# A change to a kernel

A Trainium2 kernel in Tile. Each change is traced through the code before it is run; then its result is given, and at the end why.

## The inputs

From the reference program:

~~~python
D_MODEL = 1024
BATCH = 1
SEQ = 1024
DEPTH = 2
HEAD_DIM = 64
N_HEADS = D_MODEL // HEAD_DIM
HEADS_A = 3 * N_HEADS // 8
HEADS_B = N_HEADS // 4
KV_HEADS_B = HEADS_B // 2
HEADS_C = N_HEADS - HEADS_A - HEADS_B
DILATED_PAIRS = ((128, 1), (512, 4), (2048, 16))
WINDOW_B = 128
MLSTM_CHUNK = 64
CONV_WIDTH = 5
FORGET_BIAS_LO = 3.0
FORGET_BIAS_HI = 6.0
N_BUCKETS = 32
REL_MAX_DIST = 1024
D_FF = -(-8 * D_MODEL // (3 * 256)) * 256
PLE_DIM = 256
EPS = 1e-6
NEG = -1e30
COL_SIZES = (HEADS_A * HEAD_DIM,) * 3 + (HEADS_B * HEAD_DIM, KV_HEADS_B * HEAD_DIM, KV_HEADS_B * HEAD_DIM) + (HEADS_C * HEAD_DIM,) * 4 + (4 * HEADS_C,)
D_IN = sum(COL_SIZES)
kernel_name = "hybrid_dilated_swa_mlstm_encoder"
_drawn_inputs = setup_inputs
def setup_inputs(seed: int = 0) -> dict:
    key = jax.random.key(seed)
    ks = jax.random.split(key, 16)
    f32 = jnp.float32
    def nrm(k, shape, s):
        return jax.random.normal(k, shape, f32) * s
    fb = jnp.linspace(FORGET_BIAS_LO, FORGET_BIAS_HI, HEADS_C, dtype=f32)
    zb = jnp.zeros((HEADS_C,), f32)
    return {
        'x': nrm(ks[0], (BATCH, SEQ, D_MODEL), 1.0),
        'p': nrm(ks[1], (DEPTH, BATCH, SEQ, PLE_DIM), 1.0),
        'rel_bias': nrm(ks[2], (N_BUCKETS, HEADS_A + HEADS_B), 0.2),
        'attn_norm': 1.0 + nrm(ks[3], (DEPTH, D_MODEL), 0.05),
        'w_in': nrm(ks[4], (DEPTH, D_MODEL, D_IN), D_MODEL ** -0.5),
        'qk_conv': nrm(ks[5], (DEPTH, CONV_WIDTH, 2 * HEADS_C * HEAD_DIM), CONV_WIDTH ** -0.5),
        'gate_bias': jnp.concatenate([zb, fb, zb, fb])[None] + nrm(ks[6], (DEPTH, 4 * HEADS_C), 0.1),
        'sink_logits': nrm(ks[7], (DEPTH, HEADS_B), 0.5),
        'mlstm_norm': 1.0 + nrm(ks[8], (DEPTH, HEADS_C * HEAD_DIM), 0.05),
        'w_out': nrm(ks[9], (DEPTH, D_MODEL, D_MODEL), D_MODEL ** -0.5),
        'ffn_norm': 1.0 + nrm(ks[10], (DEPTH, D_MODEL), 0.05),
        'w_up': nrm(ks[11], (DEPTH, D_MODEL, 2 * D_FF), D_MODEL ** -0.5),
        'w_down': nrm(ks[12], (DEPTH, D_FF, D_MODEL), D_FF ** -0.5),
        'ple_proj': nrm(ks[13], (DEPTH, PLE_DIM, D_MODEL), PLE_DIM ** -0.5),
        'ple_gate': nrm(ks[14], (DEPTH, D_MODEL, D_MODEL), D_MODEL ** -0.5),
        'final_norm': 1.0 + nrm(ks[15], (D_MODEL,), 0.05),
    }
def setup_inputs(seed=0):
    import zlib
    import numpy as np
    out = dict(_drawn_inputs(seed))
    spreads = {}
    factors = {'sink_logits': 64.0, 'rel_bias': 2.682}
    for name, (base, spread) in spreads.items():
        noise = np.random.default_rng([zlib.crc32(name.encode()), seed]).standard_normal(out[name].shape)
        drawn = base * np.exp(spread * noise) if base else spread * noise
        out[name] = __import__('jax').numpy.asarray(drawn.astype(out[name].dtype))
    for name, factor in factors.items():
        out[name] = (out[name] * factor).astype(out[name].dtype)
    return out
~~~

## The kernel

This version passes the check below. Parts that the changes do not touch are left out, as marked.

~~~python
import math
from contextlib import ExitStack
import numpy as np
import concourse.bass as bass
import concourse.tile as tile
from concourse import bacc as _bacc
from concourse import mybir
from concourse._compat import with_exitstack
from concourse.bass_utils import run_bass_kernel_spmd
from concourse.masks import make_identity
F32 = mybir.dt.float32
F32R = mybir.dt.float32r
AF = mybir.ActivationFunctionType
OP = mybir.AluOpType
AX = mybir.AxisListType
PSUM = bass.MemoryType.PSUM
DRAM = bass.MemoryType.DRAM
P = 128
S = 1024
D = 1024
DEPTH = 2
HD = 64
HA, HB, HC = 6, 4, 6
DFF = 2816
NFF = DFF // P
PLE = 256
NB = 32
EPS = 1e-6
NEG = -1e30
KT = D // P
NCH = S // P
GROUPS = ((64, 1, 1), (64, 4, 1), (128, 8, 2), (128, 1, 1))
FFN_CHUNKS = (8, 6, 6, 2)
NHEAD = 2
TAGS = {'pd': 'a', 'pn': 'a', 'psc': 'a', 'ppt': 'a', 'po': 'a', 'pk': 'a', 'pl': 'a', 'pss': 'a', 'psi': 'a', 'pso': 'a', 'pgc': 'a', 'a': 5, 's': 1}
NLATE = 2
NIN = 26
def ap_of(base, dims, offset):
    return bass.AP(base.tensor, base.offset + offset, dims)
def mix(*streams):
    live = [[0.0, i, g, rate] for i, (g, rate) in enumerate(streams)]
    now = 0.0
    while live:
        for s in sorted(live, key=lambda e: e[:2]):
            try:
                cost = next(s[2])
            except StopIteration:
                live.remove(s)
                break
            if cost is not None:
                now = max(now, s[0])
                s[0] += cost * s[3]
                break
            s[0] = max(s[0], now)
        else:
            raise RuntimeError("every stream waits for another")
def drain(g):
    for _ in g:
        pass
class Trunk:
    def __init__(self, ctx, tc, t):
        self.tc, self.nc, self.t = tc, tc.nc, t
        self.pinned = False
        self.tags = None
        ent = ctx.enter_context
        self.const = ent(tc.tile_pool(name="const", bufs=1))
        self.big = ent(tc.tile_pool(name="big", bufs=16))
        self.rhs = ent(tc.tile_pool(name="rhs", bufs=32))
        self.sm = ent(tc.tile_pool(name="sm", bufs=2))
        self.dram = ent(tc.tile_pool(name="dram", bufs=1, space=DRAM))
        self.att = None
        self.n = 0
        self.jobs = []
        self.njob = 0
        self.idma = 0
        self.isplit = 0
        self.wslot = self.slot
        self.beside = False
        self.weng = None
        self.spare = []
        self.ahead = 1
        self.raw = {}
        self.hl = {}
    def nm(self, s):
        self.n += 1
        return f"{s}{self.n}"
    def slot(self, s, dt=F32):
        return self.big.tile([P, S], dt, tag="s4", name=self.nm(s))
    def aslot(self, s, dt=F32):
        return self.att.tile([P, S], dt, tag="a4", name=self.nm(s), bufs=7)
    def half(self, s, dt=F32):
        return self.sm.tile([P, 512], dt, tag="s2", name=self.nm(s), bufs=10)
    def bank(self, s, tag="a"):
        if tag == "a" and self.tags:
            tag = self.tags.get(s, "s")
        return self.ps.tile([P, 512], F32, tag=tag, name=self.nm(s), bufs=(self.tags or {}).get(tag, 6 if tag == "a" else 2))
    def pairs(self, n, s, pool=None):
        pool = pool or self.rhs
        return [[tuple(pool.tile([P, 512], F32R, tag="hl", name=self.nm(s)) for _ in range(2)) for _ in range(2)]
                for _ in range(n)]
    def split(self, pair, src, cs=slice(0, 512), eng=None):
        nc = self.nc
        hi, lo = pair
        self.pin(nc.scalar.copy(hi[:, cs], src))
        self.pin((eng or nc.vector).tensor_tensor(lo[:, cs], src, hi.bitcast(F32)[:, cs], OP.subtract))
    def pin(self, ins):
        if self.pinned:
            self.tc.keep_in_program_order(ins)
    def plan(self, shape, *srcs):
        self.jobs.append((shape, srcs))
    def load(self, j):
        nc = self.nc
        while self.idma < len(self.jobs):
            shape, srcs = self.jobs[self.idma]
            if self.idma > j + (self.ahead if len(srcs) == 1 else 1):
                break
            n = math.prod(shape)
            ws = []
            for src in srcs:
                w = self.slot("wr")
                dst = w[:, :n]
                if len(shape) == 2:
                    dst = dst.rearrange("p (f c) -> p f c", f=shape[0])
                nc.sync.dma_start(dst, src)
                ws.append(w)
            self.raw[self.idma] = ws, n
            self.idma += 1
    def fetch(self, j, further=1):
        self.load(j)
        while self.isplit < len(self.jobs) and self.isplit <= j + further:
            if len(self.jobs[self.isplit][1]) > 1:
                break
            (w,), n = self.raw.pop(self.isplit)
            hl = self.wslot("wh", F32R), self.wslot("wl", F32R)
            self.split(hl, w[:, :n], slice(0, n), self.weng)
            self.hl[self.isplit] = hl
            self.isplit += 1
    def factors(self, j, skip=0):
        nc = self.nc
        self.load(j)
        (a, b), _ = self.raw.pop(j)
        self.isplit = j + 1
        ops = self.hl[j] = []
        lo, hi = slice(0, 512), slice(512, 1024)
        def put(src):
            w = self.slot("wf", F32R)
            ops.append((w[:, lo], w[:, hi]))
            self.split(ops[-1], src)
        for cs in (lo, hi)[skip:]:
            put(a[:, cs])
            yield
        s1, s2 = (self.fs.tile([P, 512], F32, tag="s", name=self.nm("s")) for _ in range(2))
        nc.gpsimd.tensor_tensor(s1, b[:, lo], b[:, hi], OP.add)
        nc.gpsimd.tensor_tensor(s2, s1, a[:, lo], OP.subtract)
        put(s2)
        yield
        put(s1)
        yield
        nc.gpsimd.tensor_tensor(s2, a[:, hi], s2, OP.subtract)
        put(s2)
        yield
        nc.gpsimd.tensor_tensor(s1, a[:, lo], b[:, lo], OP.subtract)
        put(s1)
        yield
        put(b[:, hi])
    def take(self, further=1):
        j = self.njob
        self.njob += 1
        self.fetch(j, further)
        return self.hl.pop(j)
    def product(self, hl, rhs, hf, ps, c0=0):
        nc = self.nc
        hi, lo = hl
        n = len(rhs)
        for k, r in enumerate(rhs):
            rh, rl = r[hf]
            ks = slice(c0 + k * P, c0 + k * P + P)
            nc.tensor.matmul(ps, hi[:, ks], rh, start=k == 0, stop=False)
            nc.tensor.matmul(ps, hi[:, ks], rl, start=False, stop=False)
            nc.tensor.matmul(ps, lo[:, ks], rh, start=False, stop=k == n - 1)
            if k < n - 1:
                yield 650.0
    def dense(self, rhs, halves, *evacs, after=(), tag="d"):
        hls = [self.take(int(e is evacs[-1] and len(evacs) == 1)) for e in evacs]
        steps, late = iter(after), []
        for hf in halves:
            for i, evac in enumerate(evacs):
                ps = self.bank("pd", "a" if self.r and after and (hf or i > 1) else tag)
                yield from self.product(hls[i], rhs, hf, ps)
                late.append((evac, hf, slice(hf * 512, hf * 512 + 512), ps))
                for step in next(steps, ()):
                    step()
                if not self.r or self.r[hf]:
                    for e, *args in late:
                        e(*args)
                    late.clear()
                yield 650.0
    def setup(self):
        nc, t, c = self.nc, self.t, self.const
        self.ident = c.tile([P, P], F32, name="ident")
        make_identity(nc, self.ident)
        one = self.half("one")[:, 0:P]
        nc.vector.memset(one, 1.0)
        self.ones = c.tile([P, P], F32R, name="ones")
        nc.vector.tensor_copy(self.ones, one)
        self.eps = c.tile([P, 1], F32, name="eps")
        nc.vector.memset(self.eps, EPS)
    def settings(self):
        nc, t, c = self.nc, self.t, self.const
        self.convw = c.tile([P, DEPTH, 6, 5], F32, name="convw")
        nc.sync.dma_start(self.convw, t["convw"])
        self.mnorm = c.tile([P, DEPTH, 3], F32, name="mnorm")
        nc.sync.dma_start(self.mnorm, t["mnorm"])
        nc.vector.tensor_scalar(self.mnorm, self.mnorm, 0.5, None, OP.mult)
        self.gbias = c.tile([64, DEPTH, 2], F32, name="gbias")
        nc.sync.dma_start(self.gbias, t["gbias"])
        self.sink = c.tile([P, DEPTH * HB], F32, name="sink")
        nc.sync.dma_start(self.sink, ap_of(t["sink"], [[0, P], [1, DEPTH * HB]], 0))
        self.nsink = c.tile([P, DEPTH * HB], F32, name="nsink")
        nc.vector.tensor_scalar(self.nsink, self.sink, -1.0, None, OP.mult)
    def tables(self):
        nc, t = self.nc, self.t
        n = 4 * (HA + HB)
        self.vecd = self.dram.tile([4, HA + HB, 512], F32, name="vecd")
        self.vrep = self.dram.tile([4, HA + HB, P, 512], F32, name="vrep")
        tb = self.att.tile([P, 3, 512], F32, tag="va", name=self.nm("tb"), bufs=2)
        rb, oh, mk = (tb[:, i] for i in range(3))
        tr = self.aslot("tr", F32R)
        ohr, rbr = tr[:, 0:512], tr[:, 512:]
        nc.sync.dma_start(oh, t["onehot"])
        nc.gpsimd.memset(rb[:, :n], 0.0)
        for g in range(4):
            nc.sync.dma_start(rb[g * NB : g * NB + NB, g * (HA + HB) : (g + 1) * (HA + HB)], t["rel_bias"])
        nc.sync.dma_start(mk[:n], t["bandmask"])
        nc.gpsimd.tensor_copy(ohr, oh)
        nc.vector.tensor_copy(rbr[:, :n], rb[:, :n])
        nc.vector.tensor_tensor(rbr[:, n : 2 * n], rb[:, :n], rbr[:, :n].bitcast(F32), OP.subtract)
        ps = self.bank("pv")
        for i in range(2):
            nc.tensor.matmul(ps[:n], rbr[:, i * n : i * n + n], ohr, start=i == 0, stop=i == 1)
        nc.vector.tensor_tensor(mk[:n], ps[:n], mk[:n], OP.add)
        nc.sync.dma_start(self.vecd.rearrange("g h c -> (g h) c"), mk[:n])
    def copies(self):
        nc = self.nc
        for g in range(4):
            h0, nh = (HA, HB) if g == 3 else (0, HA)
            nc.sync.dma_start(self.vrep[g, h0 : h0 + nh], ap_of(self.vecd, [[512, nh], [0, P], [1, 512]], (g * (HA + HB) + h0) * 512))
    def scratch(self):
        self.xd = self.dram.tile([KT, P, S], F32, name="xd")
        self.ud = self.dram.tile([3, S, HA * 66], F32, name="ud")
        self.yd = self.dram.tile([S, (HA + HC) * HD], F32, name="yd")
        self.sgd = self.dram.tile([3, P, S], F32, name="sgd")
        self.gd = self.dram.tile([NFF, P, S], F32, name="gd")
        self.md = self.dram.tile([64, S], F32, name="md")
        self.ad = self.dram.tile([64, NCH], F32, name="ad")
    def toeplitz(self, dst, g, h0, nh, width, shift, rows):
        src = ap_of(self.vrep, [[511, rows], [P * 512, nh], [1, width]], (g * (HA + HB) + h0) * P * 512 + shift)
        self.nc.sync.dma_start(dst, src)
    def squares(self, acc, xs, k):
        nc = self.nc
        a = acc[k % 2]
        if k < 2:
            nc.scalar.activation(a, xs, AF.Square)
        else:
            sq = self.half("sq")
            nc.scalar.activation(sq, xs, AF.Square)
            (nc.gpsimd if k in (2, 4) else nc.vector).tensor_tensor(a, a, sq, OP.add)
    def rsqrt(self, r, v, t, scale):
        nc = self.nc
        nc.scalar.activation(r, v, AF.Ln, scale=scale, bias=self.eps)
        nc.vector.tensor_scalar(t, v, -0.5 * scale, -0.5 * EPS, OP.mult, OP.add)
        nc.scalar.activation(r, r, AF.Exp, scale=-0.5)
        nc.vector.tensor_tensor(t, t, r, OP.mult)
        nc.vector.tensor_tensor(t, t, r, OP.mult)
        nc.vector.scalar_tensor_tensor(r, t, 1.5, r, OP.add, OP.mult)
    def logs(self):
        self.tc.keep_in_program_order(self.nc.scalar.preload_act_table_set("natural_log_exp_and_others"))
    def rstd(self, acc):
        nc = self.nc
        ps = self.bank("pn")
        for i, a in enumerate(acc):
            hl = self.half("ah", F32R), self.half("al", F32R)
            self.split(hl, a)
            nc.tensor.matmul(ps, self.ones, hl[0], start=i == 0, stop=False)
            nc.tensor.matmul(ps, self.ones, hl[1], start=False, stop=i == 1)
        r, t = self.half("rs"), self.half("rt")
        self.rsqrt(r, ps, t, 1.0 / D)
        return r
    def normalise(self, x, gi, acc, h, hf):
        return lambda: self.normed(x, gi, self.rstd(acc), h, hf)
    def normed(self, x, gi, r, h, hf):
        nc = self.nc
        cs = slice(hf * 512, hf * 512 + 512)
        for k in range(KT):
            y = self.half("ny")
            h[k][hf] = tuple(self.rhs.tile([P, 512], F32R, tag="hl", name=self.nm("h")) for _ in range(2))
            hi, lo = h[k][hf]
            nc.vector.scalar_tensor_tensor(y, x[k][:, cs], self.g[:, gi, k : k + 1], r, OP.mult, OP.mult)
            nc.scalar.copy(hi, y)
            if k % 2:
                nc.gpsimd.tensor_tensor(lo, y, hi.bitcast(F32), OP.subtract)
            else:
                nc.vector.tensor_tensor(lo, y, hi.bitcast(F32), OP.subtract)
    def ev_copy(self, dst, scale=None):
        nc = self.nc
        def f(hf, cs, ps):
            if self.r and self.beside:
                nc.scalar.copy(dst[:, cs], ps)
                nc.gpsimd.tensor_tensor(dst[:, cs], dst[:, cs], self.r[hf], OP.mult)
            elif self.r:
                nc.vector.scalar_tensor_tensor(dst[:, cs], ps, scale or 1.0, self.r[hf], OP.mult, OP.mult)
            elif scale is None:
                nc.scalar.copy(dst[:, cs], ps)
            else:
                nc.scalar.activation(dst[:, cs], ps, AF.Copy, scale=scale)
        return f
    def ev_parts(self, n, tls):
        def f(hf, cs, ps):
            s = 0.125 if n == "q" else 1.0
            if self.r:
                y = self.spare.pop() if self.spare else self.half("qk")
                self.nc.vector.scalar_tensor_tensor(y, ps, s, self.r[hf], OP.mult, OP.mult)
                ps, s = y, 1.0
            self.parts(n, tls, cs, ps, s)
        return f
    def parts(self, n, tls, cs, src, s=1.0):
        nc = self.nc
        heads = (slice(0, 64), slice(64, 128))
        for e, own in enumerate(heads):
            other = heads[1 - e]
            nc.scalar.activation(tls[e][own, cs], src[own], AF.Copy, scale=s)
            hi = tls[e][own, cs].bitcast(F32)
            lo = tls[2][own, cs] if n == "q" else tls[e][other, cs]
            if s == 1.0:
                nc.vector.tensor_tensor(lo, src[own], hi, OP.subtract)
            else:
                nc.vector.scalar_tensor_tensor(lo, src[own], s, hi, OP.mult, OP.subtract)
            if n == "q":
                nc.scalar.activation(tls[e][other, cs], src[own], AF.Copy, scale=s)
    def tokens(self, tl, g, T):
        if g == 0:
            return tl[:, T * P : T * P + P]
        if g == 1:
            return tl.rearrange("p (n r) -> p r n", r=4)[:, T // 2, (T % 2) * P : (T % 2) * P + P]
        return tl.rearrange("p (n r) -> p r n", r=8)[:, T, :]
    def values(self, vt, g, dst):
        nc = self.nc
        for i in range(2):
            ps = self.bank("pvt")
            for j in range(4):
                nc.tensor.transpose(ps[:, j * P : j * P + P], self.tokens(vt, g, 4 * i + j), self.ident)
            src = ps.rearrange("p (t h d) -> p t h d", t=4, h=2)
            if i:
                nc.scalar.copy(dst[:, 4:8, :, 0:64], src)
            else:
                nc.vector.tensor_copy(dst[:, 0:4, :, 0:64], src)
    def pipe(self, units, stages, lag):
        n = len(units)
        for i in range(n + lag[-1]):
            for s in range(len(stages) - 1, -1, -1):
                u = i - lag[s]
                if 0 <= u < n:
                    r = stages[s](units[u])
                    while r is None:
                        yield None
                        r = stages[s](units[u])
                    yield r
    def group_a(self, z):
        nc = self.nc
        units = [(p, g, T) for p in range(3) for g in range(3) for T in range(NCH)]
        st = {}
        def begin(p):
            va = self.att.tile([P, 3, NCH, 2, 65], F32, tag="va", name=self.nm("va"), bufs=2)
            nc.gpsimd.memset(va[:, :, :, :, 64:65], 1.0)
            vt = z.pop(("v", p))
            for g in range(3):
                self.values(vt, g, va[:, g])
            del vt
            b0, b1 = self.aslot("b"), self.aslot("b")
            self.toeplitz(b0[:, 0:512].rearrange("p (h w) -> p h w", h=2), 0, 2 * p, 2, 256, 191, P)
            bw = b0[:, 512:768].rearrange("p (h w) -> p h w", h=2)
            self.toeplitz(bw[0:64], 0, 2 * p, 2, P, 191, 64)
            self.toeplitz(bw[64:128], 0, 2 * p, 2, P, 255, 64)
            self.toeplitz(b0[:, 768:1024].rearrange("p (h w) -> p h w", h=2), 2, 2 * p, 2, P, 255, P)
            self.toeplitz(b1[:, :768].rearrange("p (h w) -> p h w", h=2), 1, 2 * p, 2, 384, 127, P)
            st["b", p], st["v", p] = (b0, b1), va
        def bias(p, g, T, e):
            b0, b1 = st["b", p]
            if g == 0:
                return b0[:, 512 + e * P : 640 + e * P] if T == 7 else b0[:, e * 256 : e * 256 + 256]
            if g == 1:
                o = e * 384 + (0 if T % 2 else P)
                return b1[:, o : o + 256]
            return b0[:, 768 + e * P : 896 + e * P]
        def score(u):
            p, g, T = u
            cost = 0.0
            if g == 0 and T == 0:
                if ("k", p) not in z:
                    return None
# ... lines 401 to 403 left out
            us = self.sm.tile([P, 2, 66], F32, tag="us", name=self.nm("us"), bufs=6)
            wide = P if g == 2 or (g == 0 and T == 7) else 256
            pss = [self.bank("psc") for _ in range(2)]
            for i in range(2):
                for e in range(2):
                    hp = slice(e * 64, e * 64 + 64) if i else slice(0, P)
                    qt, kt = q[2 if i else e][hp], k[e][hp]
                    o = pss[e][:, :wide]
                    fl = dict(start=i == 0, stop=i == 1)
                    if g == 0 and T == 7:
                        nc.tensor.matmul(o[0:64], qt[:, 960:1024], kt[:, 896:1024], **fl)
                        nc.tensor.matmul(o[64:128], qt[:, 0:64].bitcast(F32), kt[:, 0:128].bitcast(F32), **fl)
# ... lines 416 to 423 left out
            for e in range(2):
                w = slice(e * wide, e * wide + wide)
                nm = us[:, e, 65:66]
                nc.vector.tensor_tensor_reduce(pr[:, w], pss[e][:, :wide], bias(p, g, T, e), -1.0, 3e38, OP.add, OP.min, nm)
                nc.scalar.activation(pr[:, w], pr[:, w], AF.Exp, bias=nm, scale=-1.0)
            st[u] = (pr, wide, us)
            if g == 2 and T == NCH - 1:
                z.pop(("q", p)), z.pop(("k", p)), st.pop(("b", p))
            return cost + 3.4 * wide
        def flip(u):
            pr, wide, us = st[u]
            pt = self.bank("ppt")
            n = 2 * wide
            for b in range(n // P):
                nc.tensor.transpose(pt[:, b * P : b * P + P], pr[:, b * P : b * P + P], self.ident)
            pT = self.half("pT")
            nc.scalar.copy(pT[:, :wide], pt[:, :wide])
            nc.vector.tensor_copy(pT[:, wide:n], pt[:, wide:n])
            st[u] = (pT, wide, us)
            return 109.0 * (n // P)
        def weigh(u):
            p, g, T = u
            pT, wide, us = st.pop(u)
            va = st["v", p][:, g]
            po = self.bank("po")
            for e in range(2):
                o = po[:, e * 65 : e * 65 + 65]
                w0 = e * wide
                if g == 0 and T == 7:
                    nc.tensor.matmul(o[0:64], pT[:, w0 : w0 + 64], va[:, 7, e, :], start=True, stop=True)
                    nc.tensor.matmul(o[64:128], pT[:, w0 + 64 : w0 + 128], va[:, 0, e, :], start=True, stop=True)
                elif g == 2:
                    nc.tensor.matmul(o, pT[:, w0 : w0 + P], va[:, T, e, :], start=True, stop=True)
                else:
                    t0 = T if g == 0 else (T // 2) * 2
                    nc.tensor.matmul(o, pT[:, w0 : w0 + P], va[:, t0, e, :], start=True, stop=False)
                    nc.tensor.matmul(o, pT[:, w0 + P : w0 + 256], va[:, t0 + 1, e, :], start=False, stop=True)
            nc.vector.tensor_copy(us[:, :, 0:65], po[:, :130].rearrange("p (e d) -> p e d", e=2))
            flat = us.rearrange("p e d -> p (e d)")
            ud = self.ud[g][:, p * 132 : p * 132 + 132]
            if g == 0 and T < 7:
                nc.sync.dma_start(ud[64 + T * P : 192 + T * P], flat)
            elif g == 0:
# ... lines 467 to 470 left out
            else:
                nc.sync.dma_start(ud.rearrange("(n r) c -> r n c", r=8)[T], flat)
            if g == 2 and T == NCH - 1:
                st.pop(("v", p))
            return 213.0 * 2 * (wide // P)
        yield from self.pipe(units, (score, flip, weigh), (0, 2, 4))
    def combine_a(self):
        nc = self.nc
        def join(T, w, u):
            nc.vector.reciprocal(w[:, 3], u[:, :, 64])
            y = self.half("ya")
            nc.vector.tensor_tensor(y[:, :384].rearrange("p (h d) -> p h d", d=HD), u[:, :, 0:64],
                                    w[:, 3].unsqueeze(2).broadcast_to([P, HA, HD]), OP.mult)
            nc.sync.dma_start(self.yd[T * P : T * P + P, 0:384], y[:, :384])
        last = None
        for T in range(NCH):
# ... lines 487 to 492 left out
            w = self.sm.tile([P, 4, HA], F32, tag="w3", name=self.nm("w3"))
# ... lines 494 to 508 left out
    def group_b(self, li, z, yT):
# ... lines 510 to 512 left out
        def begin():
            n = NCH * 2 * 65
            tile = self.att.tile([P, 3 * n], F32, tag="va", name=self.nm("va"), bufs=2)
# ... lines 516 to 520 left out
            more = self.att.tile([P, 3, S], F32R, tag="va", name=self.nm("qk"), bufs=2)
# ... lines 522 to 532 left out
        def span(T):
            t0 = max(T - 1, 0)
            return t0, min(T + 2, NCH) - t0
        def score(u):
# ... lines 537 to 541 left out
            if h == 0:
                st["m", T] = self.sm.tile([P, HB], F32, tag="mb", name=self.nm("mb"), bufs=4)
# ... lines 544 to 546 left out
            n = nt * P
            ps = self.bank("psc")
            q, k = st["q"][h % 2], st["k"][h // 2]
            ts, ks = slice(T * P, T * P + P), slice(t0 * P, t0 * P + n)
# ... lines 551 to 559 left out
        def flip(u):
# ... lines 561 to 563 left out
            pr = st[u]
            pt = self.bank("ppt")
            for b in range(nt):
                nc.tensor.transpose(pt[:, b * P : b * P + P], pr[:, b * P : b * P + P], self.ident)
# ... lines 568 to 574 left out
        def weigh(u):
# ... lines 576 to 578 left out
            if h == 0:
                st["o", T] = self.bank("po")
            po = st["o", T]
            o = po[:, h * 65 : h * 65 + 65]
            for b in range(nt):
                nc.tensor.matmul(o, pT[:, b * P : b * P + P], st["v"][:, t0 + b, h // 2, :], start=b == 0, stop=b == nt - 1)
            if h == HB - 1:
                mb = st.pop(("m", T))
                nc.vector.tensor_tensor(mb, mb, self.sink[:, li * HB : li * HB + HB], OP.add)
                nc.scalar.activation(mb, mb, AF.Exp)
                pv = po[:, : HB * 65].rearrange("p (h d) -> p h d", d=65)
                nc.vector.tensor_tensor(mb, mb, pv[:, :, 64], OP.add)
                nc.vector.reciprocal(mb, mb)
                y = self.half("yb")
                nc.vector.tensor_tensor(y[:, :256].rearrange("p (h d) -> p h d", d=HD), pv[:, :, 0:64],
                                        mb.unsqueeze(2).broadcast_to([P, HB, HD]), OP.mult)
                st["y", T] = y
            return 213.0 * nt
        def turn(u):
# ... lines 598 to 600 left out
            y = st.pop(("y", T))
            pt = self.bank("pyt")
            for f in range(2):
                nc.tensor.transpose(pt[:, f * P : f * P + P], y[:, f * P : f * P + P], self.ident)
# ... lines 605 to 611 left out
    def turn(self, li, yT):
        nc = self.nc
        for i in range(2):
# ... lines 615 to 621 left out
            for f in range(6):
                if f >= 3:
                    sg = self.half("sg")
                    nc.sync.dma_start(sg, self.sgd[f - 3][:, i * 512 : i * 512 + 512])
                pt = self.bank("pyt")
                for j in range(4):
                    nc.tensor.transpose(pt[:, j * P : j * P + P], ys[j][:, f * P : f * P + P], self.ident)
# ... lines 629 to 648 left out
    def gates(self, li, ig, fg):
        nc = self.nc
        R = 64
# ... lines 652 to 669 left out
            def v(x):
                return x[rr] if st == 1 else x[rr, ::-1]
# ... lines 672 to 674 left out
        ex = self.sm.tile([64, 3, NCH], F32, tag="gex", name=self.nm("gex"), bufs=1)
# ... lines 676 to 697 left out
        self.cols = self.sm.tile([P, NCH, 4, 2, HC], F32, tag="cols", name=self.nm("cols"), bufs=1)
        for i, q in enumerate((q1, q2)):
            for n in range(2):
                ps = self.bank("pgc")
                for c in range(4):
                    nc.tensor.transpose(ps[:, c * P : c * P + P], q[:, (4 * n + c) * P : (4 * n + c) * P + P], self.ident)
# ... lines 704 to 707 left out
        self.alt = self.sm.tile([P, 2, 3, NCH], F32, tag="alt", name=self.nm("alt"), bufs=1)
# ... lines 709 to 711 left out
    def group_c(self, li, va, q, k):
        nc = self.nc
        cols = self.cols
        self.rc = self.sm.tile([P, NCH, HC], F32, tag="rc", name=self.nm("rc"), bufs=1)
        st = self.att.tile([P, NCH, 3, 2, 65], F32, tag="va", name=self.nm("cst"), bufs=2)
        nc.gpsimd.memset(st[:, 0, :, 0], 0.0)
        nc.gpsimd.memset(st[:, NCH - 1, :, 1], 0.0)
        def local(c, d):
            pk = self.bank("pk")
            for f in range(3):
                nc.tensor.transpose(pk[:, f * P : f * P + P], k[f][:, c * P : c * P + P], self.ident)
            ke = self.half("ke")
            nc.vector.tensor_tensor(ke[:, :384].rearrange("p (h d) -> p h d", d=HD), pk[:, :384].rearrange("p (h d) -> p h d", d=HD),
                                    cols[:, c, 1, d].unsqueeze(2).broadcast_to([P, HC, HD]), OP.mult)
            return ke
        def advance(c, d, ke):
            pl = self.bank("pl")
            for p in range(3):
                nc.tensor.matmul(pl[:, p * 130 : p * 130 + 130], ke[:, p * P : p * P + P],
                                 va[:, p, c].rearrange("p h d -> p (h d)"), start=True, stop=True)
            n = c + 1 - 2 * d
            new, old = st[:, n, :, d], st[:, c, :, d]
            nc.vector.tensor_tensor(new, old, self.alt[:, d, :, c : c + 1].broadcast_to([P, 3, 65]), OP.mult)
            pv = pl[:, :390].rearrange("p (a e x) -> p a e x", a=3, e=2)
            for o in range(2):
                hp = slice(o * 64, o * 64 + 64)
                nc.vector.tensor_tensor(new[hp], new[hp], pv[hp, :, o], OP.add)
        steps = [(c if d == 0 else NCH - 1 - c, d) for c in range(NCH - 1) for d in range(2)]
        pend = []
# ... lines 741 to 751 left out
        def decay(c):
            e = [self.aslot("ee")[:, : HC * P].rearrange("p (h t) -> p h t", t=P) for _ in range(2)]
            for d in range(2):
                sg = 1 - 2 * d
                nc.sync.dma_start(e[d], ap_of(self.md, [[0, P], [S, HC], [1, P]], 32 * d * S + c * P))
                nc.vector.tensor_tensor(e[d], e[d], cols[:, c, 2, d].unsqueeze(2).broadcast_to([P, HC, P]), OP.add)
                nc.gpsimd.affine_select(out=e[d], in_=e[d], pattern=[[0, HC], [sg, P]], compare_op=OP.is_ge, fill=NEG,
                                        base=0, channel_multiplier=-sg)
                nc.scalar.activation(e[d], e[d], AF.Exp)
            keep["e", c] = e
            return 1.0
        def score(c):
            e = keep["e", c]
            cs = slice(c * P, c * P + P)
            for i in range(2):
                ps = self.bank("pss")
                hp = slice(i * 64, i * 64 + 64)
                for j in range(3):
# ... lines 770 to 775 left out
            for i in range(2):
                ps = self.bank("psi")
                hp = slice(i * 64, i * 64 + 64)
                for j in range(3):
                    nc.tensor.matmul(ps[:, j * 130 : j * 130 + 130], q[j][hp, cs],
                                     st[hp, c, j].rearrange("p d x -> p (d x)"), start=True, stop=True)
                pv = ps[:, :390].rearrange("p (h d x) -> p h d x", h=3, d=2)
                for d in range(2):
                    nc.vector.scalar_tensor_tensor(it[:, i::2, d], pv[:, :, d], 1.0 / 32,
                                                   cols[:, c, 0, d, i::2].unsqueeze(2).broadcast_to([P, 3, 65]), OP.mult, OP.mult)
            keep["p", c] = it
            return 2600.0
        def weigh(c):
            pt, it = keep.pop(("e", c)), keep.pop(("p", c))
            for d in range(2):
                ps = self.bank("pso")
                for h in range(HC):
                    nc.tensor.matmul(ps[:, h * 65 : h * 65 + 65], pt[d][:, h], va[:, h // 2, c, h % 2, :], start=True, stop=True)
                nc.vector.tensor_tensor(it[:, :, d], it[:, :, d], ps[:, :390].rearrange("p (h x) -> p h x", h=HC), OP.add)
            den = self.sm.tile([P, HC, 2], F32, tag="den", name=self.nm("den"))
# ... lines 796 to 838 left out
    def mixers(self, li, h, after, yT, x):
        nc = self.nc
        hs = (0, 1)
        z = {}
        def plain(*names, new=self.slot, after=()):
            evs, tls = [], {}
            for n in names:
                if n[0] in ("q", "k") and len(n) == 2 and n != "kb":
                    tls[n] = [new("z", F32R) for _ in range(3 if n[0] == "q" else 2)]
                    evs.append(self.ev_parts(n[0], tls[n]))
                else:
                    tls[n] = new("z")
                    evs.append(self.ev_copy(tls[n], 0.125 if n[0] == "q" else None))
            yield from self.dense(h, hs, *evs, after=after)
            z.update(tls)
        if self.r:
            spare = self.att.tile([P, 4, 512], F32, tag="va", name=self.nm("qk"), bufs=2)
            self.spare = [spare[:, i] for i in range(4)]
        drain(plain(("v", 0), ("q", 0), ("k", 0), new=self.aslot, after=after))
        def project():
            ig, fg = self.slot("ig"), self.slot("fg")
            def evg(hf, cs, ps):
                for dst, p0 in ((ig, 0), (fg, 64)):
                    if self.r:
                        nc.vector.tensor_tensor(dst[0:64, cs], ps[p0 : p0 + 64], self.r[hf][p0 : p0 + 64], OP.mult)
                    else:
                        nc.scalar.copy(dst[0:64, cs], ps[p0 : p0 + 64])
# ... lines 866 to 868 left out
            for p in (1, 2):
                for n in "vqk":
                    yield from plain((n, p), new=self.aslot if p == 2 and n != "v" else self.slot)
            while ("q", 2) in z and ("v", 2) in z:
                yield None
            vc = self.att.tile([P, 3, NCH, 2, 65], F32, tag="va", name=self.nm("vc"), bufs=2)
# ... lines 875 to 890 left out
                def evo(hf, cs, ps):
                    if self.r:
                        nc.vector.tensor_tensor(tl[:, cs], ps, self.r[hf], OP.mult)
                        ps = tl[:, cs]
                    nc.scalar.activation(tl[:, cs], ps, AF.Tanh, scale=0.5)
                    nc.vector.tensor_scalar(tl[:, cs], tl[:, cs], 1.0, None, OP.add)
                    nc.sync.dma_start(self.sgd[j][:, cs], tl[:, cs])
# ... lines 898 to 902 left out
        def side():
            while "gates" not in z:
                yield None
            yield from self.gates(li, *z.pop("gates"))
            z["cols"] = True
            while "ua" not in z:
                yield None
            yield from self.combine_a()
        def attend():
            yield from self.group_a(z)
            z["ua"] = True
            while "qc" not in z or "cols" not in z:
                yield None
            yield from self.group_c(li, z["vc"], z["qc"], z["kc"])
            z["done"] = True
        mix((attend(), 0.85), (project(), 1.0), (side(), 1.0))
        for _ in range(KT):
            yT.append([tuple(self.rhs.tile([P, 512], F32R, tag="hl", name=self.nm("y")) for _ in range(2)) for _ in range(2)])
# ... lines 921 to 924 left out
        def stream(f):
            xt = self.slot("x")
            nc.sync.dma_start(xt, src[f])
            x.append(xt)
        def add(f, hf, ps):
            cs = slice(hf * 512, hf * 512 + 512)
            nc.vector.tensor_tensor(x[f][:, cs], x[f][:, cs], ps, OP.add)
        def rest(f, hf, acc):
            cs = slice(hf * 512, hf * 512 + 512)
            ps = self.bank("pd")
            yield from self.product(hl[f // 4], yT[6:], hf, ps, (f % 4) * 256)
            add(f, hf, ps)
            nc.sync.dma_start(self.xd[f][:, cs], x[f][:, cs])
            self.squares(acc, x[f][:, cs], f)
            yield 650.0
        def first():
# ... lines 941 to 950 left out
            def lates(hf):
                for i, w in enumerate(late):
                    ps = self.bank("pd", "d")
                    yield from self.product(w, yT[:6], hf, ps)
                    add(KT - NLATE + i, hf, ps)
                    yield 650.0
                    for _ in range(2):
                        if norm:
                            next(norm[0], None)
# ... lines 960 to 969 left out
    def layer(self, li, h, after):
        nc, t, tc = self.nc, self.t, self.tc
        yT, x = [], []
        with tc.tile_pool(name=f"att{li}", bufs=1) as self.att, tc.tile_pool(name=f"psa{li}", bufs=1, space=PSUM) as self.ps:
            self.tags = TAGS
            acc, rt, norm, rest = self.mixers(li, h, after, yT, x)
        self.tags = None
        with tc.tile_pool(name=f"psf{li}", bufs=1, space=PSUM) as self.ps:
# ... lines 978 to 985 left out
            with tc.tile_pool(name=f"fs{li}", bufs=2) as self.fs, tc.tile_pool(name=f"ffn{li}", bufs=24) as gp:
                return self.feed(li, x, acc, rt, gp, fill)
    def right(self, x, gi, r, rt, gp=None):
        nc = self.nc
        r = r()
        hf = int(gp is not None)
# ... lines 992 to 994 left out
        def put(name, src, k, pool=self.rhs, eng=nc.vector):
            hi, lo = (pool.tile([P, 512], F32R, tag="hl", name=self.nm("r")) for _ in range(2))
            nc.scalar.copy(hi, src)
            eng.tensor_tensor(lo, src, hi.bitcast(F32), OP.subtract)
            rt.setdefault(name, []).append((hi, lo))
        def norm(k):
            xs = x[k][:, cs]
            nc.vector.scalar_tensor_tensor(xs, xs, self.g[:, gi, k : k + 1], r, OP.mult, OP.mult)
# ... lines 1003 to 1028 left out
    def part(self, w, right):
        nc = self.nc
        hi, lo = w
        ps = self.bank("pd")
        for k, (rh, rl) in enumerate(right):
            ks = slice(k * P, k * P + P)
            nc.tensor.matmul(ps, hi[:, ks], rh, start=k == 0, stop=False)
            nc.tensor.matmul(ps, hi[:, ks], rl, start=False, stop=False)
            nc.tensor.matmul(ps, lo[:, ks], rh, start=False, stop=k == KT // 2 - 1)
        return ps
    def silu(self, g):
        self.tc.keep_in_program_order(self.nc.scalar.activation(g, g, AF.Silu))
    def head(self, ps):
        nc = self.nc
        g, u = self.half("g"), self.half("g")
        nc.scalar.copy(u, ps[0])
        nc.vector.tensor_tensor(g, u, ps[1], OP.add)
        return g, u
# ... lines 1047 to 1059 left out
        ps = self.part(ops[3], rt["t3"])
# ... lines 1061 to 1064 left out
        for hf, (g, t) in enumerate(((g0, u), (g1, v))):
# ... lines 1066 to 1068 left out
    def feed(self, li, x, acc, rt, gp, fill):
        nc, t = self.nc, self.t
        hs = (0, 1)
        j0, after = self.njob, None
        self.njob += NFF
        ps = [self.part(w, rt[n]) for w, n in zip(self.hl[j0], ("b11", "b21"))]
        r = self.rstd(acc)
        heads = [self.head(ps)]
        for f in range(1, 1 + NHEAD):
            ops = []
            for cs in (slice(0, 512), slice(512, 1024)):
                a, hi, lo = (gp.tile([P, 512], dt, tag="hl", name=self.nm("wf")) for dt in (F32, F32R, F32R))
# ... lines 1081 to 1101 left out
        def gather(f, pool, gs):
            g = self.pairs(1, "g", pool)[0]
            for hf in hs:
                gr = self.half("gr")
                nc.sync.dma_start(gr, self.gd[f][:, hf * 512 : hf * 512 + 512])
                self.split(g[hf], gr)
            gs.append(g)
# ... lines 1109 to 1122 left out
                    def ev(hf, cs, ps):
                        nc.vector.tensor_tensor(x[o][:, cs], x[o][:, cs], ps, OP.add)
# ... lines 1125 to 1143 left out
        for hf in hs:
            cs = slice(hf * 512, hf * 512 + 512)
            for o in range(KT):
                ps = self.bank("pd")
                drain(self.product(hl[o // 4], gs, hf, ps, (o % 4) * 256))
                nc.vector.tensor_tensor(x[o][:, cs], x[o][:, cs], ps, OP.add)
                xp[o][hf] = tuple(self.rhs.tile([P, 512], F32R, tag="hl", name=self.nm("xp")) for _ in range(2))
# ... lines 1151 to 1153 left out
        for hf in hs:
            acc = self.half("acc"), self.half("acc")
            cs = slice(hf * 512, hf * 512 + 512)
            for f in range(KT):
                pe = self.bank("pe")
                drain(self.product(pw[f // 4][(f // 2) % 2], pp, hf, pe, (f % 2) * 256))
                def ev(hf, cs, ps):
                    tg = self.half("tg")
                    nc.scalar.activation(tg, ps, AF.Tanh, scale=0.5)
                    if f == KT - 1:
                        self.logs()
                    nc.vector.scalar_tensor_tensor(tg, tg, 1.0, pe, OP.add, OP.mult)
                    nc.vector.scalar_tensor_tensor(x[f][:, cs], tg, 0.5, x[f][:, cs], OP.mult, OP.add)
                    self.squares(acc, x[f][:, cs], f)
                    if li < DEPTH - 1:
                        if hf:
                            nc.sync.dma_start(self.xd[f], x[f])
                drain(self.dense(xp, (hf,), ev))
            if li < DEPTH - 1:
                after = self.normalise(x, 2 * li + 2, acc, hn, hf)
                if hf == 0:
                    after()
                else:
                    after = [[after]]
            else:
                r = self.rstd(acc)
                for k in range(1, KT, 3):
                    nc.scalar.activation(x[k][:, cs], x[k][:, cs], AF.Copy, scale=self.g[:, 4, k : k + 1])
                for k in range(KT):
# ... lines 1183 to 1186 left out
                    nc.sync.dma_start(self.out[k, :, cs], x[k][:, cs])
        return hn, after
    def trunk(self, out):
        nc, t = self.nc, self.t
        self.out = out
        self.scratch()
        self.g = self.const.tile([P, 5, KT], F32, name="gains")
# ... lines 1194 to 1197 left out
        for hf in range(2):
# ... lines 1199 to 1206 left out
        def split(hf):
            cs = slice(hf * 512, hf * 512 + 512)
            last = None
            for k in range(KT):
# ... lines 1211 to 1214 left out
                h[k][hf] = tuple(self.rhs.tile([P, 512], F32R, tag="hl", name=self.nm("h")) for _ in range(2))
# ... lines 1216 to 1219 left out
        def scale(hf):
            acc = self.half("acc"), self.half("acc")
            for k in range(KT):
                self.squares(acc, x[k][:, hf * 512 : hf * 512 + 512], k)
            self.r[hf] = self.rstd(acc)
        self.pinned = True
        split(0)
        def free():
            x.clear()
            self.ahead = 2
        def unpin():
            self.pinned = False
        self.r = [None, None]
        after = [[unpin, lambda: split(1)], [], [self.logs], [lambda: scale(0)], [self.settings, self.tables, lambda: scale(1), free], [self.copies]]
        for li in range(DEPTH):
            h, after = self.layer(li, h, after)
            self.r = None
@with_exitstack
def trunk_kernel(ctx, tc, t, out):
    Trunk(ctx, tc, t).trunk(out)
def bucket_table():
# ... lines 1241 to 1244 left out
    for g, (half, dil, step) in enumerate(GROUPS):
        for rel in range(-255, 256):
            if abs(rel) > half or rel % step:
                continue
            n = abs(rel * dil)
# ... lines 1250 to 1254 left out
def lay_weight(w):
    l, kk, ff = w.shape
    return np.ascontiguousarray(
        w.reshape(l, kk // P, P, ff // P, P).transpose(0, 3, 2, 1, 4).reshape(l, ff // P, P, kk))
# ... lines 1259 to 1294 left out
def kernel(**inputs):
    arrays = layout(**inputs)
    nc = _bacc.Bacc("TRN2", target_bir_lowering=False, num_devices=1)
    t = {k: nc.dram_tensor(k, v.shape, mybir.dt.from_np(v.dtype), kind="ExternalInput").ap() for k, v in arrays.items()}
    out = nc.dram_tensor("out_0_dram", (KT, P, S), F32, kind="ExternalOutput").ap()
    with tile.TileContext(nc) as tc:
        trunk_kernel(tc, t, out)
    r = run_bass_kernel_spmd(nc, [arrays], core_ids=[0])
    y = np.asarray(r.results[0]["out_0_dram"])
    return np.ascontiguousarray(y.reshape(D, S).T).reshape(1, S, D)
~~~

## The check

Each version is built for the chip and then run in the instruction-level simulator with its race detector on. The run must end, and the outputs must be finite and agree with the reference within bounds. A version can fail by a data race, a semaphore race, a deadlock, NaN or inf, wrong values, a read of memory that it has not written, or a refusal by the build. The simulator fills memory that was never written with NaN and refuses most reads of bytes that still belong to an earlier tile. Tile gives a tile its slot at its first write; tiles of one tag take their slots in the order in which the code first writes them, while other ready work may be reordered; a deadlock over slots is found when the kernel is built. The race detector takes semaphore waits and drains, with what follows from them, as order. Queue order serves between TensorE's matmuls and transposes, except in the row-tile case below; on another engine it does not order a compute instruction's write after an earlier compute instruction's read, whatever the distance. It also counts as data races, when nothing orders them, two engines on one PSUM bank and 32-partition quadrant, reads included; two matmuls from different row tiles of one tiling mode into one bank and quadrant; and two Pool instructions in which different Q7 cores both read or both write the same 16 partitions, the cores being counted from each operand's start partition. A wait on an engine's compute instruction covers its earlier compute instructions. Most reads of SBUF or PSUM bytes last written under another tensor's name are refused, padding included.

## Change 1, to the kernel above

~~~diff
--- before.py
+++ after.py
@@ -32,7 +32,7 @@
 GROUPS = ((64, 1, 1), (64, 4, 1), (128, 8, 2), (128, 1, 1))
 FFN_CHUNKS = (8, 6, 6, 2)
 NHEAD = 2
-TAGS = {'pd': 'a', 'pn': 'a', 'psc': 'a', 'ppt': 'a', 'po': 'a', 'pk': 'a', 'pl': 'a', 'pss': 'a', 'psi': 'a', 'pso': 'a', 'pgc': 'a', 'a': 5, 's': 1}
+TAGS = {'psc': 'a', 'ppt': 'a', 'po': 'a', 'pk': 'a', 'pl': 'a', 'pss': 'a', 'psi': 'a', 'pso': 'a', 'pgc': 'a', 'pvt': 'a', 'pn': 'a', 'pyt': 'a', 'pv': 'a', 'pd': 'a', 'pe': 'a', 'a': 6}
 NLATE = 2
 NIN = 26
 def ap_of(base, dims, offset):
@@ -185,7 +185,7 @@
         steps, late = iter(after), []
         for hf in halves:
             for i, evac in enumerate(evacs):
-                ps = self.bank("pd", "a" if self.r and after and (hf or i > 1) else tag)
+                ps = self.bank("pd", "a" if after and (hf or i > 1) else tag)
                 yield from self.product(hls[i], rhs, hf, ps)
                 late.append((evac, hf, slice(hf * 512, hf * 512 + 512), ps))
                 for step in next(steps, ()):
~~~

### Trace

1. The diff, hunk by hunk.
- Hunk 1, `TAGS`: adds `pvt`, `pyt`, `pv`, `pe` mapped to tag `a`, raises `'a': 5` to `'a': 6`, and removes `'s': 1`. It touches the PSUM pool `psa{li}`, live while `self.tags = TAGS`.
- Hunk 2, `dense`: the tag of the `pd` bank loses the condition `self.r`. It touches tags `a` and `d` in any `dense` call with a non-empty `after`.

2. Banks in `psa`. `bank` reads `bufs=(self.tags or {}).get(tag, 6 if tag == "a" else 2)`. Before: `a` 5, `s` 1, `d` 2 (no key, default 2), total 8. After: `a` 6 and `d` 2, total 8, provided tag `s` is never used. Each tile is `[P, 512]` F32, 2 KiB per partition, one bank. The Trainium skill, "PSUM — Partial Sum Buffer", gives 8 banks per partition, so 8 × 2048 = 16384 bytes fits exactly.

3. Does a name still fall to `s`? `self.tags.get(s, "s")` would then give `bufs` 2, hence 10 banks and a refusal. Printed names inside `mixers`: `pd`, `pn`, `pv`, `pvt`, `psc`, `ppt`, `po`, `pyt`, `pgc`, `pk`, `pl`, `pss`, `psi`, `pso`. All are keys of the new table. `pe` occurs in `feed`, after `self.tags = None`, so its key has no effect there. Parts of group_b, gates, group_c, mixers, project, first and turn are left out, and a `bank` call with another name cannot be seen; on the printed lines the total is 8.

4. Hunk 2, layer 0. `self.r = [None, None]` is a non-empty list and true, so old and new conditions agree. The first `dense` has evacs v, q, k and `after` of six steps. Banks: (hf 0, i 0) `d`, (0,1) `d`, (0,2) `a`, then (1,0), (1,1), (1,2) `a`. Evacuation waits for `self.r[hf]`.
- Step 3 is `scale(0)`: `pn` on `a`. But `hf` is 1 there and `self.r[1]` is None, so `late` holds four banks: 2 `d`, 2 `a`.
- Step 4, after (1,1): `tables` takes `pv`, `scale(1)` takes `pn`, then `late` is emptied.
- Tag `a` before the flush: (0,2), (1,0), `pn` 0, (1,1), `pv`, `pn` 1, six tiles in six slots. Before the change it was five in five, with `pv` on `s`.

5. Can that peak block? Three `a` tiles are held for `late`. `pn` 0 is read by `rsqrt` (`nc.scalar.activation(r, v, AF.Ln, ...)` and the `tensor_scalar` on `v`), and `pv` by `nc.vector.tensor_tensor(mk[:n], ps[:n], mk[:n], OP.add)`. All six fit with none released. The seventh, (1,2), needs one release, and `pn` 0 is freed by readers that depend on no later bank. No cycle forms.

6. Hunk 2, layer 1. `self.r = None` after layer 0, and `feed` returns `after = [[after]]`, non-empty. Old: six `d` tiles. New: `d`, `d`, `a`, `a`, `a`, `a`. `not self.r` is true, so every bank is evacuated straight after its product. The one step, `normalise` for hf 1, runs after (0,0) and takes `pn` on `a`, freed by `rsqrt`. The hf 1 products read `h[k][1]`, which `normed` writes in that step, as before. `bank("pd", "a")` maps through `'pd': 'a'` with `bufs` 6, consistent with other users of the tag. In `feed`, the printed `self.dense(xp, (hf,), ev)` has `after=()` and keeps `d`.

7. `pvt` on `a`. In `values` each bank is written by four transposes and read by one copy in the next statement: VectorE for i 0, ScalarE for i 1, on separate tiles. `begin` takes 3 × 2 = 6 such banks per p. Each reader is traced before the next tile's first write, so the slots recycle. `psc`, `ppt` and `po` in the printed `group_a` lines are also read within their own stage.

8. `pyt` on `a` beside a held bank. In `group_b`, `st["o", T] = self.bank("po")` lives from h 0 to h 3 while `score` and `flip` take one bank each per unit, and `turn` now adds one `pyt` per T. Suspicion: `po` waits for later tiles that wait for its slot. `po` holds one slot of six, or two across a T boundary, leaving at least four. The `psc`, `ppt` and `pyt` tiles are written in code order, and the transposes of `pyt` read `y`, written at `h == HB - 1` before `turn` pops it. The reads of `pyt` are left out. The shared tag gains one slot as it gains these users.

9. Races and stale reads. No instruction is added or removed, and no operand changes shape or engine. Each tile starts with a matmul whose `start` is true (`start=k == 0`, `start=i == 0`, `start=b == 0` or `start=True`) or with a transpose, and printed readers cover only what is written: the first `n` partitions, `ps[:n]`, for `pv`, all 512 columns for `pvt`. A reused slot is handed over only after the earlier tile's release, and live tiles own whole banks, so no two engines meet on one bank through the new sharing.

10. Weighing. No fault follows from the printed lines. The remaining risks are an unseen bank name that falls to `s` (refusal) and a slot cycle in unseen code. The riskiest new access is `pv` joining tag `a` at the peak of step 4, closed by `'a': 6` against six tiles. The version is expected to pass.

Verdict before the run: it passes the check (chance of passing: 85 in 100).

### Result

The version passed the check.

## Why change 1 passed

A near version deadlocked:

~~~text
DeadlockException: Deadlock detected!
Tile gex2536_13010 (needed by I-13011, InstMemset from kernel.py::677) is waiting for a slot of tag 'gex' of pool 'sm' (bufs=1); all of that tag's slots are held by gex221_1020.
Tile pn87_365 (needed by I-370, InstMatmult from kernel.py::284) is waiting for a slot of tag 'a' of pool 'psa0' (bufs=2); all of that tag's slots are held by pd77_292, pd78_318.
Tile pd135_610 (needed by I-611, InstMatmult from kernel.py::178) is waiting for a slot of tag 'd' of pool 'psa0' (bufs=2); all of that tag's slots are held by pd51_194, pd76_267.
[cut]
~~~

From that version to this one:

~~~diff
--- before.py
+++ after.py
@@ -33,5 +33,5 @@
 FFN_CHUNKS = (8, 6, 6, 2)
 NHEAD = 2
-TAGS = {'pd': 'a', 'pn': 'a', 'psc': 'c', 'ppt': 'a', 'po': 'o', 'pk': 'a', 'pl': 'a', 'pss': 'c', 'psi': 'o', 'pso': 'o', 'pgc': 's', 'a': 2, 'c': 2, 'o': 1, 's': 1}
+TAGS = {'psc': 'a', 'ppt': 'a', 'po': 'a', 'pk': 'a', 'pl': 'a', 'pss': 'a', 'psi': 'a', 'pso': 'a', 'pgc': 'a', 'pvt': 'a', 'pn': 'a', 'pyt': 'a', 'pv': 'a', 'pd': 'a', 'pe': 'a', 'a': 6}
 NLATE = 2
 NIN = 26
@@ -186,5 +186,5 @@
         for hf in halves:
             for i, evac in enumerate(evacs):
-                ps = self.bank("pd", "a" if self.r and after and (hf or i > 1) else tag)
+                ps = self.bank("pd", "a" if after and (hf or i > 1) else tag)
                 yield from self.product(hls[i], rhs, hf, ps)
                 late.append((evac, hf, slice(hf * 512, hf * 512 + 512), ps))
~~~

The change holds because tag `a` has more slots than the first `dense` of layer 0 keeps while it waits for `self.r[hf]`. The rule comes from the code and the message: a bank in `late` is released only at its evacuation, which reads `self.r[hf]`, and that value needs a `pn` bank of tag `a` in `rstd`.

When `scale(0)` runs, two `d` banks and two `a` banks are held, so `pn` is the third `a` tile. At `scale(1)` three `pd` banks are held on `a`. `'a': 6` leaves room. With two `d` banks the pool has 8, the count per partition in the Trainium skill, "PSUM — Partial Sum Buffer".

The near version has `'a': 2`. Its message shows `pn87_365` waiting for tag `a` while `pd77_292` and `pd78_318` hold both slots, and their evacuation needs the `r` made from `pn` banks. The waits on `d` (`pd51_194`, `pd76_267` sit in the same `late`) and on `gex` likely follow from that cycle. Tile found it while building, so no program existed.

The passing kernel holds banks in `late` too; `'a': 5` protected it. Counts 3 and 4 are not run.

On a chip. No chip run of this version is shown, and a pass in the simulator leaves that open.

The trace in hindsight. The forecast was right. Steps 4 and 5 decided it: the count of banks held in `late` against the slots of `a` is the place where the near version deadlocked. Step 10 understates the margin: six tiles in six slots is sufficient, but `pn` 0 and `pv` are freed by their own readers, so three held `pd` banks plus one slot already suffice at that peak; the least count is not shown. Steps 3 and 8 rested on left-out lines. The build settles step 3, since a name falling to `s` would have needed 10 banks, and it settles the slot cycle feared in step 8 for `po` and `pyt`.

To carry over. When the slot count or membership of a PSUM tag changes, count the tiles of that tag whose readers are deferred, and check that a slot remains for the tile that those readers depend on. Also add up the banks over all tags, including any default tag that an unlisted name falls to.
